# A change to a kernel

A Trainium2 kernel in Tile. Each change is traced through the code before it is run; then its result is given, and at the end why.

## The inputs

From the reference program:

~~~python
D_MODEL = 1024
BATCH = 1
SEQ = 1024
DEPTH = 1
CHUNK = 64
D_MIX = D_MODEL
SSD_WIDTH = D_MIX // 2
ATTN_WIDTH = D_MIX - SSD_WIDTH
SSD_HEAD_DIM = 64
SSD_HEADS = SSD_WIDTH // SSD_HEAD_DIM
SSD_GROUPS = 2
SSD_HPG = SSD_HEADS // SSD_GROUPS
SSD_STATE = 128
SSD_CONV = 4
SSD_CHUNK = CHUNK
XBC_DIM = SSD_WIDTH + 2 * SSD_GROUPS * SSD_STATE
ATTN_HEAD_DIM = 64
ATTN_HEADS = ATTN_WIDTH // ATTN_HEAD_DIM
LEFT_CHUNKS = 8
BAND = (LEFT_CHUNKS + 1) * CHUNK
MAX_REL = 128
N_REL = 2 * MAX_REL + 1
FFN_DIM = 2816
FFN_CONV = 3
ADA_DIM = 6 * D_MODEL
IN_SIZES = (SSD_WIDTH, XBC_DIM, SSD_HEADS, ATTN_WIDTH, ATTN_WIDTH, ATTN_WIDTH)
IN_DIM = sum(IN_SIZES)
IN_SPLITS = [int(v) for v in np.cumsum(IN_SIZES)[:-1]]
EPS = 1e-6
kernel_name = "hymba_ssd_chunkattn_convffn_adaln"
_drawn_inputs = setup_inputs
def setup_inputs(seed: int = 0) -> dict:
    key = jax.random.key(seed)
    ks = jax.random.split(key, 24)
    f32 = jnp.float32
    nrm = lambda k, shape, sc: jax.random.normal(k, shape, f32) * sc
    u = jax.random.uniform(ks[10], (DEPTH, SSD_HEADS), f32)
    dt0 = jnp.exp(u * (jnp.log(0.1) - jnp.log(0.001)) + jnp.log(0.001))
    return {
        "x": nrm(ks[0], (BATCH, SEQ, D_MODEL), 1.0),
        "c": nrm(ks[1], (BATCH, D_MODEL), 1.0),
        "norm_mix_w": 1.0 + nrm(ks[2], (DEPTH, D_MODEL), 0.05),
        "w_ada": nrm(ks[3], (DEPTH, D_MODEL, ADA_DIM), 0.02),
        "b_ada": nrm(ks[4], (DEPTH, ADA_DIM), 0.02),
        "w_in": nrm(ks[5], (DEPTH, D_MODEL, IN_DIM), D_MODEL ** -0.5),
        "ssd_conv_w": nrm(ks[6], (DEPTH, SSD_CONV, XBC_DIM), SSD_CONV ** -0.5),
        "ssd_conv_b": nrm(ks[7], (DEPTH, XBC_DIM), 0.02),
        "dt_bias": dt0 + jnp.log(-jnp.expm1(-dt0)),
        "a_log": jnp.log(jax.random.uniform(ks[8], (DEPTH, SSD_HEADS), f32, 1.0, 16.0)),
        "d_skip": 1.0 + nrm(ks[9], (DEPTH, SSD_HEADS), 0.1),
        "ssd_norm_w": 1.0 + nrm(ks[11], (DEPTH, SSD_WIDTH), 0.05),
        "rel_bias": nrm(ks[12], (DEPTH, ATTN_HEADS, N_REL), 0.5),
        "w_out": nrm(ks[13], (DEPTH, D_MIX, D_MODEL), D_MIX ** -0.5),
        "norm_ffn_w": 1.0 + nrm(ks[14], (DEPTH, D_MODEL), 0.05),
        "w_up": nrm(ks[15], (DEPTH, D_MODEL, 2 * FFN_DIM), D_MODEL ** -0.5),
        "ffn_conv_w": nrm(ks[16], (DEPTH, FFN_CONV, 2 * FFN_DIM), FFN_CONV ** -0.5),
        "w_down": nrm(ks[17], (DEPTH, FFN_DIM, D_MODEL), FFN_DIM ** -0.5),
        "final_norm_w": 1.0 + nrm(ks[18], (D_MODEL,), 0.05),
    }
def setup_inputs(seed=0):
    import zlib
    import numpy as np
    out = dict(_drawn_inputs(seed))
    spreads = {}
    factors = {'norm_mix_w': 3.016,
     'ssd_conv_b': 7.607,
     'd_skip': 27.256,
     'ssd_norm_w': 4.061,
     'rel_bias': 3.727,
     'norm_ffn_w': 2.862}
    for name, (base, spread) in spreads.items():
        noise = np.random.default_rng([zlib.crc32(name.encode()), seed]).standard_normal(out[name].shape)
        drawn = base * np.exp(spread * noise) if base else spread * noise
        out[name] = __import__('jax').numpy.asarray(drawn.astype(out[name].dtype))
    for name, factor in factors.items():
        out[name] = (out[name] * factor).astype(out[name].dtype)
    return out
~~~

## The kernel

This version passes the check below. Parts that the changes do not touch are left out, as marked.

~~~python
from contextlib import ExitStack
import numpy as np
import concourse.bass as bass
import concourse.tile as tile
from concourse import mybir
from concourse.masks import make_identity
from concourse._compat import with_exitstack
F32 = mybir.dt.float32
F32R = mybir.dt.float32r
AF = mybir.ActivationFunctionType
ALU = mybir.AluOpType
PSUM = bass.MemoryType.PSUM
P = 128
D = 1024
S = 1024
KT = D // P
NT = S // P
H = 512
FFN = 2816
NF = FFN // P
EPS = 1e-6
WZB = 4
PB = (2, 2, 0, 4)
GRID = 1.5 * 2.0 ** 17
CMODS = (0, 3, 3, 3, 3, 3, 3, 3, 0)
PRST = 4
# ... lines 27 to 33 stand in the diff
NPK = 264
SH_M, SC_M, G_M, SH_F, SC_F, G_F = (8 * i for i in range(6))
def f32(ap):
    return ap.bitcast(F32)
class InOrder:
    def __init__(self, tc, eng):
        self.tc, self.eng, self.on, self.last = tc, eng, False, None
    def __getattr__(self, name):
        op = getattr(self.eng, name)
        if not self.on:
            return op
        def issue(*a, **k):
            with self.tc.issue_after(self.last) if self.last else ExitStack():
                i = op(*a, **k)
            self.last = i.ins
            return i
        return issue
class Plan:
    TAIL = {"PE": 185, "V": 90, "A": 90, "G": 110, "D": 50}
    ALONE = ("m", "wl")
    WIDE = 1.06
    OVER = {"PE": 0, "V": 80, "A": 100, "G": 60}
    def __init__(self, start, slack):
        self.free = dict(start)
        self.tasks, self.done, self.order = {}, {}, []
        self.rings, self.slack, self.alone = {}, slack, 0
    def ring(self, name, n):
        self.rings[name] = [n, []]
    def add(self, name, eng, ns, deps=(), prio=0, ring=None, until=None, result=0, at=0):
        self.tasks[name] = (eng, ns * self.WIDE if eng in "VA" else ns, tuple(deps), prio, ring, until, result, at)
    def ready(self, task):
        eng, _, deps, _, ring, _, _, at = task
        t = at
        for d in deps:
            if d not in self.done:
                return None
            t = max(t, self.done[d] - (self.TAIL[eng] + self.OVER.get(eng, 0) if self.tasks[d][0] == eng else 0))
        if ring:
            n, used = self.rings[ring]
            if len(used) >= n:
                if used[-n] not in self.done:
                    return None
                t = max(t, self.done[used[-n]])
        return t
    def run(self):
        left = dict(self.tasks)
        users = {}
        for k, t in left.items():
            for d in t[2]:
                users.setdefault(d, []).append(k)
        open_ = {k: 0 for k, t in left.items() if all(d in self.done for d in t[2])}
        while left:
            best, cand = {}, []
            for k in open_:
                t = left[k]
                r = self.ready(t)
                if r is None:
                    continue
                s = max(r, self.free.get(t[0], 0)) if t[0] != "D" else r
                if k[0] in self.ALONE:
                    s = max(s, self.alone)
                cand.append((s, t[3], k, t))
            assert cand, sorted(left)[:20]
            first = min(c[0] for c in cand)
            e = min((c for c in cand if c[0] == first), key=lambda c: c[1])[3][0]
            s, _, k, t = min((c for c in cand if c[3][0] == e and c[0] <= first + self.slack),
                             key=lambda c: (c[1], c[0]))
            eng, ns, deps, _, ring, until, result, _ = t
            if eng != "D":
                self.free[eng] = s + ns - min(self.OVER[eng], ns - 50)
            self.done[k] = s + ns + result + self.TAIL[eng]
            if k[0] in self.ALONE:
                self.alone = s + ns
            if ring:
                self.rings[ring][1].append(until or k)
            self.order.append((s, k))
            del left[k]
            del open_[k]
            for u in users.get(k, ()):
                if u in left and all(d in self.done for d in left[u][2]):
# ... lines 114 to 122 left out
def attention_plan(start=85850, slack=60, ahead=(0.72, 1.18)):
    pl = Plan({"PE": start, "V": start + 300, "A": start + 600, "G": start - 3000}, slack)
    for name, n in (("s", 2), ("p", 8), ("tp", 2), ("pt", 3), ("pv", 1), ("acc", 1), ("wh", 2)):
        pl.ring(name, n)
    pl.add(("FE", 5, 0, 0), "D", 0, [("F", 5, 0, 1, 23)])
    pl.rings["wh"][1].extend([("F", 1, 0, 1, 23), ("F", 1, 1, 1, 23)])
    V = {128: 300, 256: 420, 384: 560, 512: 690, 640: 810}
# ... lines 130 to 139 left out
    for n, c in enumerate(chain):
        p, which, hh = c
        for j in range(24):
# ... lines 143 to 146 left out
            ring = (None if j or c == (5, 0, 1) else "s" if p > 4 else "acc")
            pl.add(k, "PE", 227, deps, fprio(24 * n + j), ring, ("FE",) + c)
            prev = k
        if p < 4:
# ... lines 151 to 154 left out
            pl.add(("FE",) + c, "D", 0, [("FV",) + c])
            pl.add(("MV",) + c, "D", 4000, [("FV",) + c])
# ... lines 157 to 160 left out
    for n, (p, which) in enumerate(ws):
# ... lines 162 to 167 left out
        pl.add(("ld", p, which), "D", 4000, [("wl",) + ws[n - 2]] if n > 1 else [], at=at)
# ... lines 169 to 171 left out
    for p in range(4):
        for h in range(2):
            n = 2 * p + h
            if p:
                deps = [("X", (n - 3) // 2, 7, (n - 3) % 2)] if n >= 3 else []
                pl.add(("B", p, h), "D", 3600, deps, at=95000)
                pl.add(("M", p, h), "G", 330, [("B", p, h)], 4 * p + h)
            else:
                pl.add(("B", p, h), "D", 0, at=92000 + 1900 * h)
                pl.add(("M", p, h), "G", 330, [("B", p, h)], 4 * p)
        for g in range(2):
            for h in range(2):
                u = 4 * p + 2 * g + h
                for r in range(4):
# ... lines 186 to 196 left out
                    else:
                        pl.add(("S", p, i, h), "D", 0, [], 0, "s", ("X", p, i, h))
# ... lines 199 to 203 left out
        for g in range(2):
            for h in range(2):
# ... lines 206 to 226 left out
                for r in range(4):
                    i = 4 * g + r
                    last = max(t for t, bank in enumerate(BANKS[g]) if any(r in key_rows(g, j) for j in bank))
                    pl.add(("PF", p, i, h), "D", 0, [("T", p, g, h, last)])
# ... lines 231 to 234 left out
    for n in range(7):
        deps = ([], [("m", 0)], [("VL", 2, 2, 0), ("VL", 2, 2, 1)], [("VL", 3, 2, 0), ("VL", 3, 2, 1)])[n] if n < 4 else [
            ("X", 2, 7, 0), ("X", 2, 7, 1)]
        pl.add(("mload", n), "D", 8000 if n < 2 else 7000 if n < 4 else 9000, deps, at=start + 11000)
# ... lines 239 to 241 left out
def tile_block(ctx: ExitStack, tc: tile.TileContext, x, ccol, pk, w_ada, w_first, w_ft, w_z,
               w_out, w_up, w_down, bias, fnw, xt, out, dbg=None):
    nc = tc.nc
    V, A, T, G = (InOrder(tc, e) for e in (nc.vector, nc.scalar, nc.tensor, nc.gpsimd))
# ... lines 246 to 249 left out
        T.matmul(ps, lh, rh, start=start, stop=False, skip_group_check=more)
        T.matmul(ps, lh, rl, start=False, stop=False, skip_group_check=more)
        T.matmul(ps, ll, rh, start=False, stop=stop, skip_group_check=more)
# ... lines 253 to 260 left out
    const = ctx.enter_context(tc.tile_pool(name="const", bufs=1))
    rw = ctx.enter_context(tc.tile_pool(name="rw", bufs=1, reuse_waits="tile"))
    es_l = ExitStack()
    wu = es_l.enter_context(tc.tile_pool(name="wu", bufs=2, reuse_waits="tile"))
    dram = ctx.enter_context(tc.tile_pool(name="dram", bufs=1, space=bass.MemoryType.DRAM))
    pkc = const.tile([P, KT + NFFN], F32, name="pkt")
    cc, pkt = pkc[:, 0:KT], pkc[:, KT:]
    pkr = const.tile([P, NPK - NFFN], F32, name="pkr")
    rows_ = rw.tile([P, 2, D], F32, tag="w0", name="rows")
    rowa, rowb = rows_[:, 0, :], rows_[:, 1, :]
    raws = rw.tile([P, 2, D], F32, tag="w1", name="raws")
# ... lines 272 to 298 left out
    def mod_col(ft, t, at=None, q=None):
        with tc.issue_after(q) if q else ExitStack():
            mload[0] = nc.sync.dma_start(t, w_ada[ft]).ins
# ... lines 302 to 334 left out
    psv = es_p1.enter_context(tc.tile_pool(name="psv", bufs=1, space=PSUM, reuse_waits="tile"))
    es_0 = ExitStack()
    s0 = es_0.enter_context(tc.tile_pool(name="s0", bufs=1, side="right"))
    ps0b = es_0.enter_context(tc.tile_pool(name="ps0b", bufs=1, space=PSUM, side="right"))
    es_0a = ExitStack()
    ps0 = es_0a.enter_context(tc.tile_pool(name="ps0", bufs=1, space=PSUM))
    def qk_tile(dt):
        return qkp.tile([P, 1024], dt, tag="qk", name="qk")
    amix2 = const.tile([P, 16], F32, name="amix")
    amix, am1 = amix2[:, 0:8], amix2[:, 8:16]
    bmix = const.tile([P, 8], F32, name="bmix")
    affn = const.tile([P, 8], F32, name="affn")
    bffn = const.tile([P, 8], F32, name="bffn")
    def mod_scale(dst, sc, nw, kt, n=1):
        t = stat(n)
        V.tensor_tensor(t, modc[:, sc + kt:sc + kt + n], pkt[:, B_ADA + sc + kt:B_ADA + sc + kt + n],
                        ALU.add)
        V.scalar_tensor_tensor(dst[:, kt:kt + n], t, 1.0, pkr[:, nw - NFFN + kt:nw - NFFN + kt + n],
                               op0=ALU.add, op1=ALU.mult)
    def mod_shift(dst, sh, kt, n=1):
        return V.tensor_tensor(dst[:, kt:kt + n], modc[:, sh + kt:sh + kt + n],
                        pkt[:, B_ADA + sh + kt:B_ADA + sh + kt + n], ALU.add)
    na2 = const.tile([P, 16], F32, name="na")
    na, ctmp = na2[:, 0:8], na2[:, 8:16]
    qk = {}
    vv = vp.tile([P, NT, 2, 2, 2, 64], F32R, name="v")
    def new_pair(p):
        names = ("kl", "kh", "q") if p == 1 else ("q", "kh", "kl")
        qk[p] = {n: [qk_tile(F32R) for _ in range(2)] for n in names}
    evs = []
    def ev_tile():
        return evs[-1]()
    def evac_steps(p, which, hh, ps):
        d = qk[p]
        c = slice(hh * 512, hh * 512 + 512)
        up, dn = slice(64, 128), slice(0, 64)
        def move(dst, o, src, r, sc):
            nc.sync.dma_start(f32(dst[o, c]), f32(src[r, sc]))
        if which == 0:
            q0, q1 = d["q"]
            lo = ev_tile()
            qc, lc = q0[:, c], lo
            A.activation(qc, ps, AF.Copy, scale=0.125)
            move(q1, up, q0, up, c)
            yield
            vi = V.scalar_tensor_tensor(lc, ps, 0.125, f32(qc), op0=ALU.mult, op1=ALU.subtract)
            move(q1, dn, lo, up, slice(0, 512))
            move(q0, up, lo, dn, slice(0, 512))
        else:
            (kh0, kh1), (kl0, kl1) = d["kh"], d["kl"]
            hc, lc = kh0[:, c], kl0[:, c]
            A.activation(hc, ps, AF.Copy)
            for o in (up, dn):
                move(kh1, o, kh0, up, c)
            yield
            vi = V.tensor_tensor(lc, ps, f32(hc), ALU.subtract)
            for o in (up, dn):
                move(kl1, o, kl0, up, c)
            for t in (kh0, kl0):
                move(t, up, t, dn, c)
        yield vi
    def evac_qk(*a):
        return list(evac_steps(*a))[1]
    def s_tile():
        return ps1.tile([P, 1024], F32, tag="s", bufs=2, name="s")
    def score_half(p, i, h):
        d = qk[p]
        j0 = max(0, i - 4)
        n = (i - j0 + 1) * P
        parts = [(0, n)] if n <= 512 else [(0, 320), (320, 320)]
        st = s_tile()
        for pi, (a, w) in enumerate(parts):
            for ti, kn in enumerate(("kh", "kl")):
                T.matmul(st[:, 512 * pi:512 * pi + w], d["q"][h][:, i * P:(i + 1) * P],
                         d[kn][h][:, j0 * P + a:j0 * P + a + w], start=ti == 0, stop=ti == 1)
        return st
    def norm_to(xt, dst, ms):
        return A.activation(dst, xt, AF.Square, scale=1.0 / 32.0, accum_out=ms)
    def h_tp(hh, kt):
        tps = ps0.tile([P, 512], F32, tag="tp0", bufs=2, name="tp0")
        for j in range(4):
# ... lines 416 to 421 stand in the diff
        rrow.append(ps0.tile([P, 512], F32, tag="tp0", bufs=2, name="rrow"))
        for j in range(4):
            T.transpose(rrow[0][:, j * P:(j + 1) * P], xr[4 + j].to_broadcast([P, P]), ident)
    def h_steps(kt):
        tmp = s0.tile([P, 512], F32, tag="hf", bufs=2, name="hf")
        V.tensor_tensor(tmp, xts[4 + kt // 2][:, 512 * (kt % 2):512 * (kt % 2) + 512], rrow[0], ALU.mult)
        yield
        hi, lo = ht(1, kt)
        tmp = c4(tmp)
        ab = dict(scale=amix[:, kt:kt + 1], bias=bmix[:, kt:kt + 1])
        A.activation(hi, tmp, AF.Identity, **ab)
        yield
        A.activation(tmp, tmp, AF.Identity, **ab)
        V.tensor_tensor(lo, tmp, f32(hi), ALU.subtract)
        yield
    def h_block(hh, kt, tps=None):
        tmp = s0.tile([P, 512], F32, tag="hf", bufs=2, name="hf")
        if hh == 0:
            src = h_tp(0, kt) if tps is None else tps
        else:
            src = tmp
            V.tensor_tensor(tmp, xts[4 + kt // 2][:, 512 * (kt % 2):512 * (kt % 2) + 512], rrow[0], ALU.mult)
        hi, lo = ht(hh, kt)
        src, tmp = c4(src), c4(tmp)
        ab = dict(scale=amix[:, kt:kt + 1], bias=bmix[:, kt:kt + 1])
        A.activation(hi, src, AF.Identity, **ab)
        i = A.activation(tmp, src, AF.Identity, **ab)
        return i, V.tensor_tensor(lo, tmp, f32(hi), ALU.subtract)
    wsh = s0.tile([P, KT, 768], F32R, name="wsh")
    wsl = yp.tile([P, 4096], F32R, tag="y", name="wsl")[:, 0:5 * 768].rearrange(
        "p (a b) -> p a b", a=5)
    wsl2 = s0.tile([P, 3, 768], F32R, name="wsl2")
    def ws_lo(kt):
        return wsl[:, kt, :] if kt < 5 else wsl2[:, kt - 5, :]
    xts = []
    for st in range(NT):
        xts.append(qk_tile(F32))
    new_pair(0)
    def x_load(st):
        return nc.sync.dma_start(xts[st], x[st * P:(st + 1) * P, :])
    def x_square(st, eng):
        ms = stat()
        junk = (s0.tile([P, D], F32, tag="junk", name="junk") if eng is A
                else wu.tile([P, 1024], F32, tag="wh", name="xjunk"))
        if eng is A:
            norm_to(xts[st], junk, ms)
            if st > 3:
                A.activation(ms, ms, AF.Identity, bias=mhalf[:, 7:8])
        else:
            V.tensor_tensor_reduce(out=junk, in0=xts[st], in1=xts[st], scale=1.0 / D, scalar=EPS,
                                   op0=ALU.mult, op1=ALU.add, accum_out=ms)
        return ms
    rlast = []
    def x_rstd(ms):
        r = stat()
        with tc.issue_after(rlast[0]) if rlast else ExitStack():
            rlast[:] = [G.tensor_tensor(r, ms, mhalf[:, 0:1], ALU.pow).ins]
        return r
    def x_scale(st, r, eng, c=slice(0, D)):
        xc = xts[st][:, c]
        if eng is A:
            A.activation(xc, xc, AF.Copy, scale=r)
        else:
            V.tensor_scalar(xc, xc, r, None, op0=ALU.mult)
    ones = xts[NT - 1][:, 0:P]
    warm = psv.tile([P, 512], F32, tag="pv", bufs=1, name="warm")
    def warm_up(n):
        for _ in range(n):
            T.matmul(warm[:, 0:P], ident, ident, start=True, stop=True)
    G.memset(ones, 1.0)
    for st in range(4):
        xl3 = x_load(st)
    V.on = A.on = T.on = True
    A.activation(stat(), mhalf[:, 0:1], AF.Tanh)
    warm_up(WARM[0])
    V.tensor_scalar(cc, cc, 0.5, None, op0=ALU.mult)
    A.activation(ctmp, cc, AF.Tanh)
    V.scalar_tensor_tensor(ctmp, ctmp, 1.0, cc, op0=ALU.add, op1=ALU.mult)
    diag = rowb.rearrange("p (a b) -> p a b", a=KT)
    crow = []
    for j in range(2):
        k = slice(4 * j, 4 * j + 4)
        V.tensor_tensor(diag[:, k], ident.unsqueeze(1).to_broadcast([P, 4, P]),
                        ctmp[:, k].unsqueeze(2).to_broadcast([P, 4, P]), ALU.mult)
        crow.append(ps0b.tile([P, 512], F32, tag="acc0", bufs=2, name="crow"))
        T.matmul(crow[j], ones, rowb[:, 512 * j:512 * j + 512], start=True, stop=True)
    warm_up(WARM[1])
    V.scalar_tensor_tensor(am1, pkt[:, B_ADA + SC_M:B_ADA + SC_M + 8], 1.0, pkt[:, NMIX:NMIX + 8],
                           op0=ALU.add, op1=ALU.mult)
    def row_c(j):
        V.tensor_copy(rowa[:, 512 * j:512 * j + 512], crow[j])
    adw = wu.tile([P, 2, 1024], F32, tag="w2", bufs=1, name="adat2")
    md_t = [wu.tile([P, 1024], F32, tag="wh", name="adat"), adw[:, 0, :]]
    md_p = stat(4)
    for n, t in enumerate(md_t):
        for j in range(2):
            c = slice(512 * j, 512 * j + 512)
            with tc.issue_after(xl3.ins):
                ml = nc.sync.dma_start(t[:, c], w_ada[(SC_M, SH_M)[n]][:, c])
    def mod_dot(k):
        n, j = divmod(k, 2)
        t = md_t[n][:, 512 * j:512 * j + 512]
        V.tensor_tensor_reduce(out=t, in0=t, in1=crow[j], scale=1.0, scalar=0.0,
                               op0=ALU.mult, op1=ALU.add, accum_out=md_p[:, k:k + 1])
        if k == 1:
# ... lines 527 to 532 stand in the diff
    for st in range(4):
# ... lines 534 to 540 stand in the diff
            row_c(1)
        if st < 1:
            x_scale(st, rs[st], V)
    x_scale(1, rs[1], A)
    for st in (2, 3):
        x_scale(st, rs[st], A, first)
    def first_qk(acc, n, hh, kts, js=slice(0, 4)):
        w = slice(n * P, (n + 1) * P)
        for kt in kts:
            mm3(c4(acc)[:, js], wsh[:, kt, w], ws_lo(kt)[:, w], *(t[:, js] for t in ht(hh, kt)),
                kt == 0 and js.start == 0, kt == KT - 1, hh == 0)
    def first_v(vps, hh, kts, bs=range(4)):
        for b in bs:
            for kt in kts:
                mm3(vps[b], hth[hh][:, b, kt, :], htl[hh][:, b, kt, :], wsh[:, kt, 256:768],
                    ws_lo(kt)[:, 256:768], kt == 0, kt == KT - 1)
    def evac_v(vps, hh, b):
        o = vv[:, 4 * hh + b].rearrange("p q h s d -> p (q h) s d")
# ... lines 559 to 567 stand in the diff
        for h in range(2):
            t = rowb[:, 512 * h:512 * h + 512]
            with tc.issue_after(xload.ins):
                nc.sync.dma_start(t, bias[h][:, 128:640])
            G.memset(t[0:64, 448:512], -1e30)
            be.append(t)
    xr = {}
    for hh in range(2):
        accs = [ps0.tile([P, 512], F32, tag="acc0", bufs=2, name="acc0") for n in range(2)]
        vps = [psv.tile([P, 512], F32, tag=t, bufs=1, name="vps") for t in ("acc", "pv")]
        vps += [ps0b.tile([P, 512], F32, tag="acc0", bufs=2, name="vps") for n in range(2)]
        split_at = KT - (1, 4)[hh]
        evs.append(lambda: s0.tile([P, D], F32R, tag="junk", name="evl")[:, 0:512])
        tail = range(split_at, KT)
        for kt in range(KT):
            if hh == 0:
                if kt == 0:
                    bm, ml = mods_first()
                else:
                    at = last_lo.ins if kt == 1 else wlo.ins
                    mod_col(SC_M + kt, wu.tile([P, 1024], F32, tag="wh", name="adat"), at, ml)
                    mod_col(SH_M + kt, adw[:, kt % 2, :], last_lo.ins if kt == 2 else at, ml)
                    V.scalar_tensor_tensor(amix[:, kt:kt + 1], modc[:, SC_M + kt:SC_M + kt + 1],
                                           pkt[:, NMIX + kt:NMIX + kt + 1], am1[:, kt:kt + 1],
                                           op0=ALU.mult, op1=ALU.add)
                    bm = mod_shift(bmix, SH_M, kt)
                t = raw_tile(768)
                if kt > 5:
                    with tc.issue_after(mload[0]):
                        ml = x_load(kt - 2).ins
                    with tc.issue_after(i.ins):
                        xr[kt - 2] = x_rstd(x_square(kt - 2, A))
                with tc.issue_after(ml):
                    wload = nc.sync.dma_start(t, w_first[kt])
                with tc.issue_after(bm.ins) if not kt else ExitStack():
                    whi = A.activation(wsh[:, kt, :], t, AF.Copy) if kt else V.tensor_copy(wsh[:, kt, :], t)
                with tc.issue_after(bm.ins):
                    wlo = V.tensor_tensor(ws_lo(kt), t, f32(wsh[:, kt, :]), ALU.subtract)
                for st in range(4, NT):
                    if XL[st - 4] == kt:
                        V.tensor_copy(xts[st][:, 0:1], amix[:, min(kt, 5):min(kt, 5) + 1])
                        if st > 5:
                            with tc.issue_after(wload.ins):
                                xload = x_load(st)
            if hh == 0:
                with tc.issue_after(whi.ins) if kt == 6 else ExitStack():
                    i, last_lo = h_block(0, kt, tps=tps if kt else None)
            elif kt < 3:
                for k in ((1, 2, 3), (4, 5), (6, 7))[kt]:
                    with tc.issue_after(vlast) if k == 1 else ExitStack():
                        hb = h_block(1, k)
                    if k == 3:
                        wpin = hb
                    mpin = [hb[1].ins]
            if hh == 0 and kt == 0:
                for st in (2, 3):
                    x_scale(st, rs[st], A, rest)
            if hh == 0 and kt < KT - 1:
                tps = h_tp(0, kt + 1)
            if hh == 0 and kt == 0:
                warm_up(WARM[5])
                V.on = A.on = T.on = False
            if hh == 0:
                for st in range(4, NT):
                    if XS[st - 4] == kt and st > 5:
                        with tc.issue_after((last_lo if st == 7 else i).ins):
                            xr[st] = x_rstd(x_square(st, V if st == 7 else A))
                if kt == KT - 1:
                    for k in range(4):
                        with tc.issue_after(xload.ins):
                            xload = nc.sync.dma_start(xts[4 + k], xt[k])
                        if k == 1:
                            bias_early()
                    with tc.issue_after(xload.ins):
                        nc.sync.dma_start(pkr, pk)
            if kt < split_at:
                for n in range(2):
                    first_qk(accs[n], n, hh, (kt,))
                first_v(vps, hh, (kt,))
        T.on, T.last = True, None
        if hh == 0:
            steps = h_steps(0)
            V.on = A.on = True
            V.last = A.last = None
            for b in range(4):
                first_v(vps, 0, tail, (b,))
                if b == 2:
                    rstd_row()
                    next(steps)
                evac_v(vps, 0, b)
                if b > 1:
                    next(steps)
            vlast = V.last
            for n in range(2):
                first_qk(accs[n], n, 0, tail)
                evac_qk(0, n, 0, accs[n])
            V.on = A.on = False
        else:
            for n in range(2):
                first_qk(accs[n], n, 1, tail)
                mpin.append(evac_qk(0, n, 1, accs[n]).ins)
            es_0a.close()
            ps1 = es_p1.enter_context(tc.tile_pool(name="ps1", bufs=1, space=PSUM,
                                                   reuse_waits="tile"))
            for b in range(4):
                first_v(vps, 1, tail, (b,))
                if b == 0:
                    s00 = [score_half(0, 0, h) for h in BOTH]
                evac_v(vps, 1, b)
        T.on = False
    es_0.close()
    with tc.issue_after(mpin[-1]):
        V.tensor_scalar(pkr[:, SNW:SCW], pkr[:, SNW:SCW], 512.0 ** 0.5, None, op0=ALU.mult)
    pp = es_at.enter_context(tc.tile_pool(name="pp", bufs=8, side="right", reuse_waits="tile"))
    bp = es_at.enter_context(tc.tile_pool(name="bp", bufs=3, side="right", reuse_waits="tile"))
    ptp = es_at.enter_context(tc.tile_pool(name="ptp", bufs=1, side="right", reuse_waits="tile"))
    evp = es_at.enter_context(tc.tile_pool(name="evp", bufs=1, side="right", reuse_waits="tile"))
    evs.append(lambda: evp.tile([P, 512], F32R, tag="ev", name="ev"))
    pst = es_p1.enter_context(tc.tile_pool(name="pst", bufs=1, space=PSUM, side="right",
                                           reuse_waits="tile"))
    ya = yp.tile([P, NT, 512], F32, tag="y", name="ya")
    for hh in range(2):
        nc.sync.dma_start(ya[:, 4 * hh:4 * hh + 4, 256:512], c4(xts[2 + hh]))
    pt = ptp.tile([P, 6, 512], F32R, name="pt")
    ptc = [0]
    def p_tile():
        return pp.tile([P, 640], F32, tag="p", name="p")
    def tp_tile():
        return pst.tile([P, 512], F32, tag="tp", bufs=2, name="tp")
    class Weighted:
# ... lines 698 to 700 left out
        def turn(self, t):
            p, g, h = self.at
            tps, used = tp_tile(), 0
            for j in BANKS[g][t]:
                for r in key_rows(g, j):
                    c = (j - max(0, 4 * g + r - 4)) * P
                    T.transpose(tps[:, used:used + P], probs[p, 4 * g + r, h][:, c:c + P], ident)
# ... lines 708 to 710 left out
            self.parts[t] = pt[:, 2 * k, 0:used], pt[:, 2 * k + 1, 0:used], tps[:, 0:used]
        def high(self, t):
            hi, lo, tps = self.parts[t]
            A.activation(hi, tps, AF.Copy)
        def low(self, t):
            hi, lo, tps = self.parts[t]
            V.tensor_tensor(lo, tps, f32(hi), ALU.subtract)
        def weigh(self, t):
            p, g, h = self.at
            if t == 0:
                self.pv = psv.tile([P, 512], F32, tag="pv", bufs=1, name="pv")
# ... lines 722 to 732 left out
        def copy(self):
            self.tl = ptp.tile([64, 512], F32, tag="tl", bufs=1, name="tl")
            A.activation(self.tl, self.pv[64:128, :], AF.Copy)
# ... lines 736 to 746 left out
    def conv_silu(ft, dst):
        if ft == 4:
            ps = rowb
        else:
            if ft == 6:
                ps = early["s"]
            else:
                wh, wl = wu_pair(w_ft[ft], A, V)
# ... lines 755 to 767 left out
    for which in range(2):
        with tc.issue_after(wpin[0].ins), tc.issue_after(wpin[1].ins):
            wfirst.append(wu_pair(w_ft[8 + which], A, V))
# ... lines 771 to 788 left out
        V.tensor_tensor_reduce(out=dst, in0=src, in1=bsl, scale=-1.0, scalar=3e38,
                               op0=ALU.add, op1=ALU.min, accum_out=nm)
# ... lines 791 to 810 left out
    def do_C(p, g, h):
        pairs[p, g, h].copy()
# ... lines 813 to 820 left out
    def do_ld(p, which):
        wts[p, which] = t = raw_tile()
        nc.sync.dma_start(t, w_ft[4 + 2 * (p - 4) if p > 3 else 6 + 2 * p + which])
# ... lines 824 to 832 left out
    def do_F(p, which, hh, j):
        if j == 0:
            if (which, hh) == (0, 0) and p < 4:
                new_pair(p)
            if p < 5:
                accs_[p, which, hh] = psv.tile([P, 512], F32, tag="acc", bufs=1, name="acc")
# ... lines 839 to 842 left out
        kt, k = divmod(j, 3)
# ... lines 844 to 864 left out
    def do_mload(n):
        if n < 4:
# ... lines 867 to 869 left out
            nc.sync.dma_start(t, w_ada[mod_[n][2]].rearrange("p (a b) -> p a b", a=NT))
        else:
            mod_[n] = qk_tile(F32), rowa, todo.pop(0)
            nc.sync.dma_start(mod_[n][0], w_ada[mod_[n][2]])
    def do_m(n):
        t, row, k = mod_[n]
        V.tensor_tensor_reduce(out=t, in0=t, in1=row, scale=1.0, scalar=0.0, op0=ALU.mult, op1=ALU.add,
                               accum_out=modc[:, k:k + 1])
# ... lines 878 to 901 left out
    acc_ = bcp.tile([P, 64], F32, name="acc")
# ... lines 903 to 908 left out
    wos = bcp.tile([P, 3, D], F32, name="wos")
# ... lines 910 to 913 left out
    def stage(slot):
        return wu.tile([P, D], F32, tag="wh", name="wst") if slot < 2 else wos[:, (1, 2, 0, 1, 2, 0)[slot - 2], :]
# ... lines 916 to 925 left out
    gbias = [pkt[:, B_ADA + o:B_ADA + o + 8] for o in (G_M, G_F)]
# ... lines 927 to 942 left out
    for ft in range(4):
        xt = bcp.tile([P, S], F32, tag="rm", bufs=2, name="xst")
        conv_mods(5 + ft, conv_silu(ft, xt))
        for hh in range(2):
            tps = tp_tile()
            for j in range(4):
                T.transpose(tps[:, j * P:(j + 1) * P], xt[:, (4 * hh + j) * P:(4 * hh + j + 1) * P],
                            ident)
            A.activation(xs[:, 4 * hh:4 * hh + 4, ft * P:(ft + 1) * P],
                         tps.rearrange("p (a b) -> p a b", a=4), AF.Copy)
# ... lines 953 to 975 left out
    def wout_store(slot, t):
        h = bcp.tile([P, D], F32R, tag="rm", bufs=2, name="woh")
# ... lines 978 to 986 left out
    wsd = [[dram.tile([P, D], F32, name=f"ws{n}{k}") for n in "hl"] for k in range(4)]
    acd = dram.tile([64, P], F32, name="acd")
    wzp = es_t.enter_context(tc.tile_pool(name="wzp", bufs=1, side="right", reuse_waits="tile"))
    def wz_weights(ch):
# ... lines 991 to 993 left out
        for a in range(4):
# ... lines 995 to 997 left out
            nc.sync.dma_start(t, w_z[ch, :, a * 520:(a + 1) * 520])
# ... lines 999 to 1002 left out
    def z_tile(ch, st, wz):
        if st < 2 or st // 2 == (3, 2)[ch]:
            ps = psv.tile([P, 512], F32, tag=("acc", "pv")[st % 2], bufs=1, name="zps")[:, 0:260]
        else:
            ps = s_tile()[:, 0:260]
        for kt in range(KT):
# ... lines 1009 to 1152 left out
    T.on = False
# ... lines 1154 to 1209 left out
    def ssd_turn(c, y):
        tps = x_tile()
        for j in range(4):
            pe(T.transpose, tps[:, j * P:(j + 1) * P], y[:, j * P:(j + 1) * P], ident)
        turned.append(A.activation(xs[:, c, :], tps, AF.Copy).ins)
    x1d = dram.tile([S, D], F32, name="x1d")
# ... lines 1216 to 1290 left out
        V.scalar_tensor_tensor(ms, m[0], EPS, m[1], op0=ALU.add, op1=ALU.add)
# ... lines 1292 to 1344 left out
    def h_raw(sts):
        g, half = len(sts), sts[0] // 4
        for k0 in range(0, KT, 4 // g):
            tps = x_tile()
            for a in range(4 // g):
                kt = k0 + a
                for i, st in enumerate(sts):
                    o = (a * g + i) * P
                    T.transpose(tps[:, o:o + P], x1[kt // 4][:, st, kt % 4 * P:(kt % 4 + 1) * P], ident)
            for a in range(4 // g):
# ... lines 1355 to 1357 left out
                i_, sc, bs = tps[:, a * g * P:(a + 1) * g * P], affn[:, kt:kt + 1], bffn[:, kt:kt + 1]
# ... lines 1359 to 1503 left out
    T.on = True
# ... lines 1505 to 1509 left out
    V.on = A.on = True
# ... lines 1511 to 1539 left out
    hcb.tile([P, D], F32, tag="s0", name="s0")
# ... lines 1541 to 1588 left out
    V.on = A.on = T.on = False
# ... lines 1590 to 1596 left out
    bufs = {}
    def buf(name, n=D):
# ... lines 1599 to 1867 left out
        V.tensor_tensor(ot[row][:, halves[0]], p1[row], fnr[:, halves[0]], ALU.mult)
    def out_lo(row, r, eng=A):
        o = ot[row][:, halves[0]]
        if eng is A:
            A.activation(o, o, AF.Copy, scale=r)
        else:
            G.tensor_scalar(o, o, r, 1.0, op0=ALU.mult, op1=ALU.mult)
        out_dma(row, halves[0])
    def last_steps(row, ps, o=None):
        for j, (ab, k) in enumerate(last):
            if o is None:
                step(W, ab, k, (row,))
            else:
                half_step(ps, ab, k, slice(row * P, (row + 1) * P), o, row == 3 and o is right and j == 0)
    def row_r(row):
        return rstd2((sq[row, 0], sq[row, 1]))
    E = ps4.tile([P, 512], F32, tag="e3", name="dn")[:, 0:256]
    fold(3, right, W[3][:, right])
    base, both, ms, r3 = stat(), stat(), stat(), stat()
    V.tensor_scalar(base, sq[3, 1], EPS, None, op0=ALU.add)
    last_steps(0, W[0])
    fold(0, full, W[0])
    square(0, 0, p1[0])
    out_w(0)
    last_steps(1, W[1])
    r = row_r(0)
    fold(1, full, W[1])
    out_hi(0, r)
    square(1, 0, p1[1])
    out_lo(0, r)
    out_w(1)
    last_steps(2, W[2])
    r = row_r(1)
    fold(2, full, W[2])
    out_hi(1, r)
    square(2, 0, p1[2])
    out_lo(1, r, G)
    last_steps(3, W[3][:, left], left)
    fold(3, left, W[3][:, left])
    r = row_r(2)
    square(3, 0, p1[3][:, left])
    G.tensor_tensor(both, base, sq[3, 0], ALU.add)
    out_w(2)
    last_steps(3, E, right)
    out_hi(2, r)
    out_lo(2, r)
    fold(3, right, E)
    V.tensor_tensor_reduce(out=junk_()[:, 0:256], in0=p1[3][:, right], in1=p1[3][:, right], scale=1.0 / D,
                           scalar=both, op0=ALU.mult, op1=ALU.add, accum_out=ms)
    G.tensor_tensor(r3, ms, mhalf[:, 0:1], ALU.pow)
    out_hi(3, r3)
    for c in (left, right):
        V.scalar_tensor_tensor(ot[3][:, c], p1[3][:, c], r3, fnr[:, c], op0=ALU.mult, op1=ALU.mult)
        out_dma(3, c)
    T.on = V.on = A.on = False
    es_s.close()
    es_ht.close()
    es_l.close()
    es_h.close()
    es_y.close()
def _layout(i):
    a = {k: np.asarray(v) for k, v in i.items()}
    w_in = a["w_in"][0]
    cols = lambda v, n: v.reshape(n, P).T
    ex = lambda v: np.broadcast_to(v.reshape(1, -1), (P, v.size))
    fcw = a["ffn_conv_w"][0].reshape(3, 2, NF, P).transpose(3, 2, 1, 0).reshape(P, -1)
    pk = np.concatenate([
        cols(a["b_ada"][0], 48), cols(a["norm_mix_w"][0], 8), cols(a["norm_ffn_w"][0], 8),
        cols(a["ssd_norm_w"][0], 4),
        a["ssd_conv_w"][0].reshape(4, 8, P).transpose(2, 1, 0).reshape(P, -1),
        cols(a["ssd_conv_b"][0], 8), fcw, ex(a["dt_bias"][0]), ex(a["a_log"][0]), ex(a["d_skip"][0])],
        axis=1)
    wq, wk, wv = (w_in[:, 1544 + 512 * j:1544 + 512 * (j + 1)] for j in range(3))
    pairs = [w[:, p * P:(p + 1) * P] for p in range(4) for w in (wq, wk, wv)]
    w_first = np.concatenate([pairs[j] for j in (0, 1, 2, 5, 8, 11)], axis=1).reshape(KT, P, 768)
    ft = [w_in[:, 512 + P * j:512 + P * (j + 1)] for j in range(8)] + [pairs[j] for j in (3, 4, 6, 7, 9, 10)]
    w_ft = np.stack([w.reshape(KT, P, P).transpose(1, 0, 2).reshape(P, KT * P) for w in ft])
    wz = np.concatenate([w_in[:, 0:512], w_in[:, 1536:1544]], axis=1)
    w_z = wz.reshape(KT, P, 2, 260).transpose(2, 1, 0, 3).reshape(2, P, KT * 260)
    wb = a["w_up"][0].reshape(2, 4, P, 2, NF, P).transpose(4, 3, 0, 2, 1, 5).reshape(NF, 2, 2, P, 512)
# ... lines 1948 to 1956 stand in the diff
    return {k: np.ascontiguousarray(v) for k, v in arrs.items()}
def kernel(**inputs):
    import concourse.bacc as bacc
    from concourse.bass_utils import run_bass_kernel_spmd
    nc = bacc.Bacc("TRN2", target_bir_lowering=False, num_devices=1,
                   dynamic_dma_scratch_size=1024)
    arrays, args = {}, []
    for name, v in _layout(inputs).items():
        arrays[f"in_{name}_dram"] = v
        args.append(nc.dram_tensor(f"in_{name}_dram", v.shape, mybir.dt.from_np(v.dtype),
                                   kind="ExternalInput").ap())
    o = nc.dram_tensor("out_0_dram", (S, D), F32, kind="ExternalOutput").ap()
    with tile.TileContext(nc, schedule_with_timeline_sim=True) as tc:
        tile_block(tc, *args, o)
    r = run_bass_kernel_spmd(nc, [arrays], core_ids=[0])
    return np.asarray(r.results[0]["out_0_dram"]).reshape(1, S, D)
~~~

## The check

Each version is built for the chip and then run in the instruction-level simulator with its race detector on. The run must end, and the outputs must be finite and agree with the reference within bounds. A version can fail by a data race, a semaphore race, a deadlock, NaN or inf, wrong values, a read of memory that it has not written, or a refusal by the build. The simulator fills memory that was never written with NaN and refuses most reads of bytes that still belong to an earlier tile. Tile gives a tile its slot at its first write; tiles of one tag take their slots in the order in which the code first writes them, while other ready work may be reordered; a deadlock over slots is found when the kernel is built.

## Change 1, to the kernel above

~~~diff
--- before.py
+++ after.py
@@ -27,7 +27,7 @@
 BOTH, H0, H1 = (0, 1), (0,), (1,)
 XL = (3, 4, 7, 7)
 XS = (4, 6, 7, 7)
-WARM = (5, 8, 10, 1, 1, 3)
+WARM = (5, 8, 7, 0, 1, 3)
 KH = NF // 2
 B_ADA, NMIX, NFFN, SNW, SCW, SCB, FCW, DTB, ALOG, DSK = (
     0, 48, 56, 8, 12, 44, 52, 184, 192, 200)
@@ -416,6 +416,8 @@
             T.transpose(tps[:, j * P:(j + 1) * P], xts[4 * hh + j][:, kt * P:(kt + 1) * P], ident)
             if hh + kt == 0 and j < 3:
                 warm_up(WARM[j + 2])
+                if j == 0:
+                    mod_product()
         return tps
     rrow = []
     def rstd_row():
@@ -527,6 +529,10 @@
             for j in range(2):
                 V.scalar_tensor_tensor(amix[:, 0:1], md_p[:, j:j + 1], pkt[:, NMIX:NMIX + 1],
                                        amix[:, 0:1] if j else am1[:, 0:1], op0=ALU.mult, op1=ALU.add)
+    mps = psv.tile([P, 512], F32, tag="acc", bufs=1, name="mps")
+    def mod_product():
+        for k in range(4):
+            T.matmul(mps[:, 0:1], md_t[1][:, k * P:(k + 1) * P], ctmp[:, k:k + 1], start=k == 0, stop=k == 3)
     row_c(0)
     first, rest = slice(0, 256), slice(256, D)
     rs = []
@@ -534,7 +540,6 @@
         ms = x_square(st, A)
         if st == 3:
             mod_dot(0)
-            mod_dot(1)
         V.tensor_scalar(ms, ms, EPS, None, op0=ALU.add)
         rs.append(x_rstd(ms))
         if st == 0:
@@ -559,9 +564,9 @@
         split(o[:, :, 0, :], o[:, :, 1, :], vps[b][:, 0:256].rearrange("p (a d) -> p a d", d=64), A, V)
         V.tensor_copy(xts[2 + hh][:, 256 * b:256 * b + 256], vps[b][:, 256:512])
     def mods_first():
-        for k in (2, 3):
+        for k in (1, 3):
             mod_dot(k)
-        return V.scalar_tensor_tensor(bmix[:, 0:1], md_p[:, 2:3], pkt[:, B_ADA + SH_M:B_ADA + SH_M + 1],
+        return V.scalar_tensor_tensor(bmix[:, 0:1], mps[:, 0:1], pkt[:, B_ADA + SH_M:B_ADA + SH_M + 1],
                                       md_p[:, 3:4], op0=ALU.add, op1=ALU.add), ml.ins
     be = []
     def bias_early():
@@ -1948,9 +1953,12 @@
     w_up = np.stack([wb[:, 0, 0], wb[:, 0, 1], wb[:, 1, 1], wb[:, 1, 0]], axis=2)
     r = np.arange(P)[:, None] - np.arange(640)[None, :] + 512
     idx = np.clip(r, -128, 128) + 128
+    w_ada = a["w_ada"][0].T.reshape(48, P, D).copy()
+    sh = a["w_ada"][0][0:512, SH_M * P:(SH_M + 1) * P]
+    w_ada[SH_M, :, 0:512] = sh.reshape(4, P, P).transpose(1, 0, 2).reshape(P, 512)
     arrs = dict(
         x=a["x"][0], ccol=np.concatenate([cols(a["c"][0], KT), pk[:, 0:NFFN]], axis=1), pk=pk[:, NFFN:],
-        w_ada=a["w_ada"][0].T.reshape(48, P, D), w_first=w_first, w_ft=w_ft, w_z=w_z,
+        w_ada=w_ada, w_first=w_first, w_ft=w_ft, w_z=w_z,
         w_out=a["w_out"][0].reshape(KT, P, D), w_up=w_up, w_down=a["w_down"][0].reshape(NF, P, D),
         bias=a["rel_bias"][0][:, idx], fnw=np.broadcast_to(a["final_norm_w"][None, :], (P, D)),
         xt=a["x"][0, 512:].T.reshape(4, 2, P, 512).transpose(0, 2, 1, 3).reshape(4, P, D))
~~~

### Trace

1. The hunks, in the diff's order.
- WARM goes from (5, 8, 10, 1, 1, 3) to (5, 8, 7, 0, 1, 3): fewer dummy matmuls into the `warm` tile.
- `h_tp` gains a call to `mod_product()` when hh + kt == 0 and j == 0.
- A new PSUM tile `mps` is added (pool psv, tag "acc", bufs=1), with `mod_product`, four matmuls into `mps[:, 0:1]`.
- `mod_dot(1)` leaves the st == 3 trip.
- `mods_first` runs `mod_dot` for k = 1 and 3, and reads `mps[:, 0:1]` in place of `md_p[:, 2:3]`.
- `_layout` rewrites columns 0 to 511 of `w_ada[SH_M]`.

2. WARM. WARM[2] is used at j == 0, WARM[3] at j == 1 and WARM[4] at j == 2; WARM[5] is used after the first `h_tp(0, 1)`. `warm_up(0)` runs an empty loop. `warm` is still written by `warm_up(WARM[0])`, five times. Nothing printed reads its result. This place closes.

3. Layout against the matmul. SH_M = 0, so `sh` is rows 0 to 511, columns 0 to 127 of the weight W. After the reshape to (4, 128, 128) and the transpose (1, 0, 2), element [p, k*128 + m] holds W[k*128 + p, m]. For k = 0 the matmul takes `md_t[1][:, 0:128]` as stationary operand and `ctmp[:, 0:1]` as moving operand. A matmul computes lhsT.T @ rhs, so out[m] gains the sum over p of W[p, m]*ctmp[p, 0]. For k = 3 the columns are 384:512 and the rows 384 to 511. `cols(c, 8)` puts c[k*128 + p] at [p, k], and ctmp = (tanh(c/2) + 1)*(c/2), which is silu(c). The four terms therefore give inputs 0 to 511.

4. The other half. `mod_dot(3)` has n = 1, j = 1 and reads `md_t[1][:, 512:1024]` with `crow[1]`. Those columns keep the old transposed layout. The sum of `mps`, b_ada and `md_p[:, 3:4]` is thus the right formula for shift tile 0. `md_p[:, 2:3]` is no longer written, and its only printed reader is gone. Whether left-out code loads `w_ada[0]` again cannot be seen; the printed `mod_col(SH_M + kt, ...)` starts at kt = 1.

5. Does `amix[:, 0:1]` come in time with `mod_dot(1)` moved? `mod_dot(0)` still writes `md_p[:, 0:1]` at st == 3. `mod_dot(1)` is now the first call in `mods_first`, and its k == 1 branch forms `amix[:, 0:1]` from `md_p` columns 0 and 1. The first consumer is `A.activation(hi, src, AF.Identity, **ab)` in `h_block(0, 0)`, traced later. The order holds.

6. Operand legality. Both matmul operands are F32 in SBUF with K = 128, M = 128, N = 1, and the output is one column of one bank. start is set only for k == 0 and stop only for k == 3; the group is the only user of its bank while it is open, `warm` being under tag "pv". The `V.scalar_tensor_tensor` has one tensor input in PSUM, `mps[:, 0:1]`; the bias column and `md_p[:, 3:4]` are in SBUF. The Trainium skill's PSUM page allows a VectorE instruction at most one tensor input from PSUM, so this stands.

7. Slot of tag "acc". psv has one slot for it. The next tile of that tag is `vps[0]` of hh = 0, first written by `first_v(vps, 0, (0,))` at the end of trip kt = 0. It must wait for the accesses to `mps`. Those matmuls need `hth`, which `h_block(0, 0)` makes from `bmix`, so the order runs the same way and makes no cycle between those two tiles.

8. Who writes `mps` before its first read? The trace of trip hh = 0, kt = 0 goes as follows. The first statement is `bm, ml = mods_first()`. It traces `mod_dot(1)`, `mod_dot(3)` and then `V.scalar_tensor_tensor(bmix[:, 0:1], mps[:, 0:1], ...)`. After that come the weight load, `whi`, `wlo`, and only then `i, last_lo = h_block(0, kt, tps=tps if kt else None)`.

9. Is there an earlier call of `h_tp(0, 0)`? `mod_product` has one call site, inside `h_tp` under `hh + kt == 0 and j < 3` and `j == 0`. `h_tp(0, 0)` is reached through `src = h_tp(0, kt) if tps is None else tps`, and tps is None exactly at kt = 0. The only other printed call is `h_tp(0, kt + 1)`, which starts at kt + 1 = 1. The st loop calls `x_square`, `mod_dot(0)`, `x_rstd`, `row_c(1)` and `x_scale`, and none of them transposes. The stretch from the definition of `mod_product` to the start of trip kt = 0 is fully printed, and it holds no other call.

10. Can the builder turn the two round? Dependencies are taken from the access history in trace order. When the read is traced, `mps` has no writer, so no read-after-write edge to the matmuls exists. The matmuls come later and gain a write-after-read edge on the read. `T.on` orders only PE work and `V.on` only VectorE work. Furthermore `wlo` is tied by `issue_after(bm.ins)` behind the read on VectorE. The edge that exists forces the wrong order: read first, then write.

11. What does the read meet? The bank under tag "acc" has no earlier printed psv user, and `mps` has no data and no slot yet, since a slot comes at the first write. The simulator fills unwritten memory with NaN and tracks the written bits of PSUM. If the read is let through, `bmix[:, 0:1]` becomes NaN; the access itself is the earlier event. A cycle between the slot given by the matmul and the write-after-read edge, or a refusal at build, is possible as the form in which it surfaces, but the cause is the same read of an unwritten tile.

12. Forecast. The layout, the arithmetic, the operand rules and the slot succession hold. The deciding fault is certain on every schedule: `mods_first` consumes `mps` before `h_block(0, 0)` calls the only writer. The version is expected to fail with a read of memory never written. A deadlock or a builder refusal over the same access is less likely, and NaN further on would follow from it.

Verdict before the run: it reads memory that it has not written, or goes out of bounds (chance of passing: 4 in 100).

### Result

The version read memory that it had not written, or went out of bounds.

~~~text
RuntimeError: Attempt to read data for psum tensor mps_172 (id: 4) accessed memory that's uninitialized
~~~

## Trying a fix

Steps 8 to 11 found it. The message's `mps_172` is the `mps` tile whose column 0 `mods_first` reads; id 4 is the simulator's own label. Its only writer, `mod_product`, is traced later, inside `h_block(0, 0)`, so `h_tp(0, 0)` has to be traced before `mods_first`.

~~~diff
--- before.py
+++ after.py
@@ -588,4 +588,5 @@
             if hh == 0:
                 if kt == 0:
+                    tps = h_tp(0, 0)
                     bm, ml = mods_first()
                 else:
@@ -617,5 +618,5 @@
             if hh == 0:
                 with tc.issue_after(whi.ins) if kt == 6 else ExitStack():
-                    i, last_lo = h_block(0, kt, tps=tps if kt else None)
+                    i, last_lo = h_block(0, kt, tps=tps)
             elif kt < 3:
                 for k in ((1, 2, 3), (4, 5), (6, 7))[kt]:
~~~

The four matmuls now precede the `bmix` read in the trace, so the read waits for them. PE work keeps its order, and `h_tp(0, 0)` needs only first column blocks whose scaling is already traced. No tile or bank is added, and `vps[0]` takes the "acc" slot after the read. The risks left are a schedule shift against left-out code and an unseen reader of the altered weight block. A pass is likely. Chance of passing: 88 in 100.

The patched version passed the check.

The run confirms that tracing `h_tp(0, 0)` before `mods_first` cures the fault: the read receives the product. The patched version was not run on a chip. The patch gives up no part of the change and keeps the printed PE order. A direct `mod_product()` call before `mods_first()`, with the call in `h_tp` removed, is another place, but would put the matmuls before the first transposes. The run tested the WARM counts and the layout only together, not each alone.

## Why change 1 failed

Tile takes dependencies from the order in which the code issues accesses, so a read waits only for writers traced before it. Before the change, `mods_first` itself ran `mod_dot(2)`, which wrote `md_p[:, 2:3]`, just ahead of the `bmix` instruction that read it. The change moved the writer into a helper and left the read where it stood.

A chip would be harmed (not run). The Trainium skill's PSUM page says that data persists from the previous kernel, and that a fresh process reads 0.0. So `bmix[:, 0:1]` would lack the shift product over inputs 0 to 511, or hold stale data instead, with no checker to object.

The trace in hindsight. The forecast was right. Steps 8 and 9 decided it, and both hold. Step 11 left open a deadlock, a build refusal or a later NaN; the message settles that the read itself is reported. The layout and arithmetic in steps 3 and 4 stand unchanged in the patched version, which passed. Step 4 notes that another load of `w_ada[0]` in left-out lines could not be seen, and does not rest the verdict on it.

To carry over. When a change moves a value to a new tile whose writer is called from inside a helper, find the first call that really reaches the writer and compare its place with the first read; a nested function's definition standing above the reader proves nothing.
